# A change to a kernel

A Trainium2 kernel in Tile. Each change is traced through the code before it is run; then its result is given, and at the end why.

## The inputs

From the reference program:

~~~python
D_MODEL = 1024
BATCH = 1
SEQ = 1024
DEPTH = 2
CHUNK = 64
D_BRANCH = 768
N_BRANCH = 3
CONV_K = 31
GMLP_BLOCK = 128
GMLP_HEADS = 4
GMLP_HD = D_BRANCH // GMLP_HEADS
POOL_WINDOWS = (2, 4, 8, 16)
POOL_GROUPS = 4
POOL_GD = D_BRANCH // POOL_GROUPS
D_FF = 2 * D_MODEL
FFN_K = 3
EPS = 1e-6
OFF_CONV = 0
OFF_GMLP = 2 * D_BRANCH
OFF_POOL = 4 * D_BRANCH
OFF_GATE = 5 * D_BRANCH
N_IN = 5 * D_BRANCH + N_BRANCH * D_MODEL
kernel_name = "hybrid_conv_gmlp_pool_encoder"
_first_inputs = setup_inputs
_narrow_inputs = setup_inputs
~~~

The reference program's inputs, by name, type and shape:

~~~text
x: float32 [1, 1024, 1024]
attn_norm_g: float32 [2, 1024]
w_in: float32 [2, 1024, 6912]
b_in: float32 [2, 6912]
conv_w: float32 [2, 31, 768]
conv_ln_g: float32 [2, 768]
conv_ln_b: float32 [2, 768]
conv_proj: float32 [2, 768, 1024]
gmlp_ln_g: float32 [2, 768]
gmlp_ln_b: float32 [2, 768]
gmlp_ws: float32 [2, 4, 128, 128]
gmlp_bs: float32 [2, 4, 128]
gmlp_proj: float32 [2, 768, 1024]
pool_w: float32 [2, 4, 192, 192]
pool_scale: float32 [2, 768]
pool_proj: float32 [2, 768, 1024]
w_out: float32 [2, 1024, 1024]
ffn_norm_g: float32 [2, 1024]
w_up: float32 [2, 1024, 4096]
ffn_conv_w: float32 [2, 3, 4096]
w_down: float32 [2, 2048, 1024]
final_norm_g: float32 [1024]
~~~

## The kernel

This version passes the check below.

~~~python
from contextlib import ExitStack
import concourse.bass as bass
import concourse.tile as tile
from concourse import mybir
from concourse._compat import with_exitstack
from concourse.masks import make_identity
F32 = mybir.dt.float32
F32R = mybir.dt.float32r
AF = mybir.ActivationFunctionType
ALU = mybir.AluOpType
P = 128
D = 1024
S = 1024
L = 2
H = 512
NH = S // H
DB = 768
KD = D // P
KB = DB // P
DFF = 2048
KF = DFF // P
CONV_K = 31
WINDOWS = (2, 4, 8, 16)
HEADS = 4
HD = DB // HEADS
BLK = 128
CHUNK = 64
NB = H // BLK
EPS = 1e-6
AHEAD, RAW_AHEAD = 3, 2
SUM_AHEAD = 9
S2_AHEAD, REST_AHEAD = 14, 7
N_SLOTS, N_TT, N_S, N_RAW, N_SPLIT = 37, 6, 8, 5, 5
PUMP = (1.4, 3, 5)
WU = 1024
POOL_PAIRS = [
    (k, m)
    for m in range(KB)
    for k in range(KB)
    if set(range(k * P // HD, ((k + 1) * P - 1) // HD + 1))
    & set(range(m * P // HD, ((m + 1) * P - 1) // HD + 1))
]
NPP = len(POOL_PAIRS)
N_GLU, N_V, N_U, N_ZP, N_GATE = 12, 6, 6, 6, 24
T_GLU = 0
T_V = T_GLU + N_GLU
T_U = T_V + N_V
T_ZP = T_U + N_U
T_GATE = T_ZP + N_ZP
T_PROJ = T_GATE + N_GATE
T_MIX = T_PROJ + 24
T_OUT = T_MIX + 2
T_UP = T_OUT + KD
T_DOWN = T_UP + 2 * KF
N_TILES = T_DOWN + 2 * KD
C_BA, C_BB, C_BU, C_BP, C_BG, C_BV = 0, 6, 12, 18, 24, 48
C_CW = 54
C_CLG = C_CW + KB * CONV_K
C_CLB = C_CLG + KB
C_GLG = C_CLB + KB
C_GLB = C_GLG + KB
C_PS = C_GLB + KB
C_NG = C_PS + KB
C_FG = C_NG + KD
C_FC = C_FG + KD
C_LAST = C_FC + 3 * 2 * KF
N_PAR = C_LAST + KD
GATE_BLOCKS = [("gate", j) for j in range(N_GATE // 2)]
IN_BLOCKS = (
    [("glu", 0), ("v", 0), ("v", 1), ("zp", 0)]
    + [("glu", 1), ("v", 2), ("zp", 1), ("u", 0)]
    + [("glu", 2), ("zp", 2), ("u", 1), ("u", 2)]
    + [("glu", 3)] + GATE_BLOCKS[0:3]
    + [("glu", 4)] + GATE_BLOCKS[3:6]
    + [("glu", 5)] + GATE_BLOCKS[6:12]
)
EARLY = 4
KEEP = 4
def in_tiles(kind, j):
    if kind == "glu":
        return T_GLU + 2 * j + 1, T_GLU + 2 * j
    t = {"v": T_V, "u": T_U, "zp": T_ZP, "gate": T_GATE}[kind] + 2 * j
    return t, t + 1
@with_exitstack
def encoder(ctx: ExitStack, tc: tile.TileContext, xt, wts, par, bs, wst, cnt, out):
    nc = tc.nc
    const = ctx.enter_context(tc.tile_pool(name="const", bufs=1))
    lay = ctx.enter_context(tc.tile_pool(name="lay", bufs=1))
    up = ctx.enter_context(tc.tile_pool(name="up", bufs=N_SLOTS))
    wp = ctx.enter_context(tc.tile_pool(name="wp", bufs=1))
    sm = ctx.enter_context(tc.tile_pool(name="sm", bufs=4))
    dp = ctx.enter_context(tc.tile_pool(name="dp", bufs=1, space=bass.MemoryType.DRAM))
    pm = ctx.enter_context(tc.tile_pool(name="pm", bufs=6, space=bass.MemoryType.PSUM))
    pst = ctx.enter_context(tc.tile_pool(name="pst", bufs=2, space=bass.MemoryType.PSUM))
    def slot(name):
        return up.tile([P, 2, H], F32R, tag="u", name=name)
    def wide(name):
        return up.tile([P, S], F32, tag="u", name=name)
    def temp(name):
        return wp.tile([P, H], F32, tag="t", name=name, bufs=N_TT)
    def load_tile(name):
        return wp.tile([P, H], F32, tag="s", name=name, bufs=N_S)
    def half(h):
        return slice(h * H, (h + 1) * H)
    parts = [const.tile([P, N_PAR], F32, name=f"par_{l}") for l in range(L)]
    ones = const.tile([P, P], F32, name="ones")
    nc.gpsimd.memset(ones, 1.0)
    ones_r = const.tile([P, P], F32R, name="ones_r")
    nc.vector.tensor_copy(ones_r, ones)
    ident = const.tile([P, P], F32, name="ident")
    make_identity(nc, ident)
    mhalf = const.tile([P, NB], F32, name="mhalf")
    nc.gpsimd.memset(mhalf, -0.5)
    cnt_sb = const.tile([P, KB, 16], F32, name="cnt_sb")
    raw_units, operands, prepares = [], [], []
    def unit(l, t, c0, c1):
        raw_units.append((l, t, c0, c1))
        return len(raw_units) - 1
    def plan_plain(l, t, c0, c1):
        operands.append(("raw", (l, t, c0), [unit(l, t, c0, c1)]))
    def plan_first(l, ta):
        for j in range(2):
            operands.append(("raw", (l, ta, j * H), [unit(l, ta, j * H, (j + 1) * H)]))
    def plan_second(l, ta, tb, early):
        prepares.append((
            len(operands) - (S2_AHEAD if early else SUM_AHEAD),
            prepare_early if early else prepare, (l, ta, tb),
        ))
        operands.append(("s2", (l, ta, tb), []))
    def plan_rest(l, ta, tb, early):
        key = (l, ta, tb)
        if early:
            prepares.append((len(operands) - REST_AHEAD, prepare_rest, key))
        operands.append(("s3", key, []))
        operands.append(("s1", key, []))
        operands.append(("raw", (l, tb, H), [unit(l, tb, H, 2 * H)]))
        operands.append(("s4", key, []))
    def plan_blocks(l, pairs):
        for ta, _ in pairs[:EARLY]:
            plan_first(l, ta)
        for ta, tb in pairs[:EARLY]:
            plan_second(l, ta, tb, True)
        for n, (ta, tb) in enumerate(pairs):
            if n >= EARLY:
                plan_first(l, ta)
                plan_second(l, ta, tb, False)
            plan_rest(l, ta, tb, n < EARLY)
    raws, sums, split = {}, {}, {}
    state = {"raw": 0, "split": 0, "used": 0, "dma": None, "credit": 0}
    def load_to(n):
        while state["raw"] < min(n, len(raw_units)):
            i = state["raw"]
            l, t, c0, c1 = raw_units[i]
            w = wp.tile([P, H], F32, tag="raw", name=f"raw_{i}", bufs=N_RAW)
            ins = nc.sync.dma_start(w[:, : c1 - c0], wts[l, t, :, c0:c1])
            state["dma"] = ins.ins
            raws[i] = (w, c1 - c0)
            state["raw"] += 1
    def reload(dst, src):
        with tc.issue_after(state["dma"]):
            nc.sync.dma_start(dst, src)
    def quarters(key):
        l, ta, tb = key
        return [wts[l, t, :, c : c + H] for t in (ta, tb) for c in (0, H)]
    def begin(name, first):
        s = load_tile(name)
        state["dma"] = nc.sync.dma_start(s, first).ins
        return s
    def more(s, *others):
        for o in others:
            nc.gpsimd.dma_start(s, o, accum_op=ALU.add)
        return s
    def prepare(key):
        a11, a12, a21, a22 = quarters(key)
        n = f"{key[0]}_{key[1]}"
        s1, s2 = begin(f"s1_{n}", a21), begin(f"s2_{n}", a11)
        s3, s4 = begin(f"s3_{n}", a11), begin(f"s4_{n}", a12)
        more(s1, a22)
        more(s2, s1)
        more(s3, a21)
        more(s4, s2)
        for k, s in (("s1", s1), ("s2", s2), ("s3", s3), ("s4", s4)):
            sums[k, key] = s
    def prepare_early(key):
        a11, _, a21, a22 = quarters(key)
        sums["s2", key] = more(begin(f"s2_{key[0]}_{key[1]}", a11), a21, a22)
    def prepare_rest(key):
        a11, a12, a21, a22 = quarters(key)
        n = f"{key[0]}_{key[1]}"
        s1, s3, s4 = begin(f"s1_{n}", a21), begin(f"s3_{n}", a11), begin(f"s4_{n}", a12)
        more(s1, a22)
        more(s3, a21)
        more(s4, a11, s1)
        for k, s in (("s1", s1), ("s3", s3), ("s4", s4)):
            sums[k, key] = s
    for l in range(L):
        plan_blocks(l, [in_tiles(*b) for b in IN_BLOCKS])
        for i in range(4):
            t, n = T_MIX + i // 2, NPP // 2 * P
            plan_plain(l, t, *((0, H) if i % 2 == 0 else (H, n)))
        for br in (2, 1, 0):
            for d in range(KD):
                plan_plain(l, T_PROJ + br * KD + d, 0, H)
                plan_plain(l, T_PROJ + br * KD + d, H, KB * P)
        for h in range(NH):
            for m in range(KD):
                for j in range(2):
                    plan_plain(l, T_OUT + m, j * H, (j + 1) * H)
        plan_blocks(l, [(T_UP + 2 * i, T_UP + 2 * i + 1) for i in range(KF)])
        for h in range(NH):
            if l + 1 == L and h + 1 == NH:
                continue
            for m in range(KD):
                for kh in range(2):
                    for j in range(2):
                        plan_plain(l, T_DOWN + kh * KD + m, j * H, (j + 1) * H)
    for kh in (0, 1, 1):
        for m in range(KD):
            for j in range(2):
                plan_plain(L - 1, T_DOWN + kh * KD + m, j * H, (j + 1) * H)
    def split_to(n):
        while state["split"] < min(n, len(operands)):
            i = state["split"]
            kind, key, ids = operands[i]
            cols = H
            if kind == "raw":
                load_to(ids[0] + 1)
                src, cols = raws[ids[0]]
            else:
                src = sums.pop((kind, key))
            s = wp.tile([P, 2, H], F32R, tag="split", name=f"split_{i}", bufs=N_SPLIT)
            nc.scalar.copy(s[:, 0, :cols], src[:, :cols])
            nc.vector.tensor_tensor(
                s[:, 1, :cols], src[:, :cols], s[:, 0, :cols].bitcast(F32), op=ALU.subtract
            )
            split[i] = s
            state["split"] += 1
    later = []
    def operand(kind, key):
        i = state["used"]
        assert operands[i][:2] == (kind, key), (operands[i], kind, key)
        state["used"] += 1
        while prepares and prepares[0][0] <= i:
            _, make, what = prepares.pop(0)
            make(what)
        split_to(i + 1 + AHEAD)
        ids = [k for o in operands[i : i + 1 + AHEAD] for k in o[2]]
        load_to(max(ids, default=-1) + 1 + RAW_AHEAD)
        if later and i >= 4:
            later.pop(0)()
        return split.pop(i)
    background = []
    def pump(n):
        state["credit"] = state["credit"] + n if background else 0
        while state["credit"] >= 1 and background:
            job = background.pop(0)
            try:
                next(job)
                state["credit"] -= 1
                background.insert(1, job)
            except StopIteration:
                pass
    def drain():
        while background:
            pump(1000)
    def mms(ps, w, acts, first, last, cols=slice(0, H), at=0, again=False):
        n = len(acts)
        for k, a in enumerate(acts):
            wsl = slice(at + k * P, at + (k + 1) * P)
            for j, (i0, i1) in enumerate(((0, 0), (0, 1), (1, 0))):
                nc.tensor.matmul(
                    ps[:, cols], w[:, i0, wsl], a[:, i1, cols],
                    start=first and k == 0 and j == 0,
                    stop=last and k == n - 1 and j == 2,
                    skip_group_check=again,
                )
    def halves(u, f):
        nc.scalar.copy(u[:, 0], f)
        nc.vector.tensor_tensor(u[:, 1], f, u[:, 0].bitcast(F32), op=ALU.subtract)
    def split_slot(name, f):
        u = slot(name)
        halves(u, f)
        return u
    def whole_of(u):
        return u[:, 1].bitcast(F32)
    def halves_of(u):
        nc.scalar.copy(u[:, 0], whole_of(u))
        nc.vector.tensor_tensor(u[:, 1], whole_of(u), u[:, 0].bitcast(F32), op=ALU.subtract)
    def add(o, a, b, op=ALU.add):
        nc.vector.tensor_tensor(o, a, b, op=op)
    class Block:
        def __init__(self, l, ta, tb, ops, name):
            self.l, self.ta, self.tb, self.ops, self.name = l, ta, tb, ops, name
            self.z = None
        def first(self):
            self.z = wide(f"z1_{self.name}")
            self.run = pm.tile([P, H], F32, tag="mm", name=f"run_{self.name}")
            w = operand("raw", (self.l, self.ta, 0))
            mms(self.run, w, self.ops["B11"], True, True)
            p1 = temp(f"p1_{self.name}")
            nc.scalar.copy(p1, self.run)
            ps = pm.tile([P, H], F32, tag="mm", name=f"c11_{self.name}")
            w = operand("raw", (self.l, self.ta, H))
            mms(ps, w, self.ops["B21"], True, True)
            add(self.z[:, half(0)], ps, p1)
        def second(self):
            key = (self.l, self.ta, self.tb)
            mms(self.run, operand("s2", key), self.ops["T2"], False, True, again=True)
            self.u2 = temp(f"u2_{self.name}")
            nc.scalar.copy(self.u2, self.run)
        def rest(self, dst21, dst22, n_pump=0):
            key, ops, run, u2 = (self.l, self.ta, self.tb), self.ops, self.run, self.u2
            ps = pm.tile([P, H], F32, tag="mm", name=f"c21_{self.name}")
            mms(ps, operand("s3", key), ops["T3"], True, True)
            p7 = temp(f"p7_{self.name}")
            nc.scalar.copy(p7, ps)
            pump(n_pump)
            mms(run, operand("s1", key), ops["T1"], False, True, again=True)
            add(dst22, p7, run, ALU.subtract)
            pump(n_pump)
            mms(ps, operand("raw", (self.l, self.tb, H)), ops["T4"], False, True, again=True)
            add(dst21, ps, u2, ALU.subtract)
            pump(n_pump)
            mms(run, operand("s4", key), ops["B22"], False, True, again=True)
            pump(n_pump)
            return run
    def rsqrt_sums(ss, c0, nc_, n, name):
        nb = nc_ // P
        st = pst.tile([P, H], F32, tag="st", name=f"st_{name}")
        for b in range(nb):
            nc.tensor.matmul(
                st[:, b : b + 1], ss[:, c0 + b * P : c0 + (b + 1) * P], ones[:, 0:1],
                start=True, stop=True,
            )
        var = sm.tile([P, NB], F32, tag="var", name=f"var_{name}")
        nc.vector.tensor_scalar(var[:, :nb], st[:, :nb], 1.0 / n, EPS, op0=ALU.mult, op1=ALU.add)
        rs = sm.tile([P, NB], F32, tag="rs", name=f"rs_{name}")
        nc.gpsimd.tensor_tensor(rs[:, :nb], var[:, :nb], mhalf[:, :nb], op=ALU.pow)
        rp = sm.tile([P, 2, NB], F32R, tag="rp", name=f"rp_{name}")
        nc.vector.tensor_copy(rp[:, 0, :nb], rs[:, :nb])
        nc.vector.tensor_tensor(
            rp[:, 1, :nb], rs[:, :nb], rp[:, 0, :nb].bitcast(F32), op=ALU.subtract
        )
        dg = wp.tile([P, 2, H], F32R, tag="dg", name=f"dg_{name}", bufs=1)
        for j in range(2):
            nc.vector.tensor_tensor(
                dg[:, j, :nc_].rearrange("p (b t) -> p b t", t=P),
                ident[:, None, :].broadcast_to([P, nb, P]),
                rp[:, j, :nb].bitcast(F32)[:, :, None].broadcast_to([P, nb, P]),
                op=ALU.mult,
            )
        return dg, nc_
    def rsqrt_rows(parts_of, name):
        dg, nc_ = parts_of
        r = pst.tile([P, H], F32, tag="st", name=f"r_{name}")
        for j in range(2):
            nc.tensor.matmul(r[:, :nc_], ones_r, dg[:, j, :nc_], start=j == 0, stop=j == 1)
        return r
    x_dram = [dp.tile([P, KD, S], F32, name=f"x_{i}") for i in range(2 * L)]
    def x_load(src, h, name, gated=True):
        xq = []
        for j in range(4):
            t = up.tile([P, 2, H], F32, tag="u", name=f"x_{name}_{j}")
            s = src[:, j::4, half(h)]
            if gated:
                reload(t, s)
            else:
                nc.sync.dma_start(t, s)
            xq.append(t)
        return xq
    def x_part(xq, k):
        return xq[k % 4][:, k // 4]
    def square(sq, xq, k, cols, name):
        s = temp(f"sq_{name}_{k}")
        nc.scalar.activation(s[:, cols], x_part(xq, k)[:, cols], AF.Square)
        if sq is None:
            return s
        add(sq[:, cols], sq[:, cols], s[:, cols])
        return sq
    def normed_tile(xq, r, l, col, k):
        f = x_part(xq, k)
        nc.vector.scalar_tensor_tensor(
            f, f, parts[l][:, col + k : col + k + 1], r, op0=ALU.mult, op1=ALU.mult
        )
    def normed(xq, r, l, col):
        for k in range(KD):
            normed_tile(xq, r, l, col, k)
    def first_operands(xq, name):
        ops = {"B11": [], "B21": []}
        for key, s in (("B11", 0), ("B21", 1)):
            for j in range(4):
                u = slot(f"{key}_{name}_{j}")
                halves(u, xq[j][:, s])
                ops[key].append(u)
        return ops
    def start_phase(l, col, x0, x1, sq1, name, ops, blocks, late):
        at = 2 if late else 1
        for b in blocks[:at]:
            b.first()
        rows = rsqrt_sums(sq1, 0, H, D, f"{name}_1")
        blocks[at].first()
        r = rsqrt_rows(rows, f"{name}_1")
        for b in blocks[at + 1 :]:
            b.first()
        t3 = []
        ops["T2"] = []
        for j in range(4):
            b11, b12, b22 = x_part(x0, j), x_part(x1, j), x_part(x1, j + 4)
            for k in (j, j + 4):
                normed_tile(x1, r, l, col, k)
            t3.append(temp(f"t3_{name}_{j}"))
            add(t3[j], b12, b22, ALU.subtract)
            add(b12, b11, b12, ALU.subtract)
            add(b11, t3[j], b11, ALU.subtract)
            ops["T2"].append(split_slot(f"T2_{name}_{j}", b11))
        ops["T3"] = [split_slot(f"T3_{name}_{j}", t3[j]) for j in range(4)]
        for b in blocks:
            b.second()
        ops["T1"] = [split_slot(f"T1_{name}_{j}", x_part(x1, j)) for j in range(4)]
        ops["T4"] = []
        for j in range(4):
            b21 = x_part(x0, j + 4)
            add(b21, b21, x_part(x0, j))
            ops["T4"].append(split_slot(f"T4_{name}_{j}", b21))
        ops["B22"] = [split_slot(f"B22_{name}_{j}", x_part(x1, j + 4)) for j in range(4)]
    layer = {}
    def load_constants(l):
        ws = lay.tile([P, HEADS, BLK], F32, tag="ws", name=f"ws_{l}")
        bst = load_tile(f"bs_{l}")
        nc.sync.dma_start(ws, wst[l])
        nc.gpsimd.memset(ws[CHUNK:, :, :CHUNK], 0.0)
        nc.sync.dma_start(
            bst[:, : HEADS * BLK], bs[l : l + 1, :].broadcast_to([P, HEADS * BLK])
        )
        rowsum = pst.tile([P, H], F32, tag="st", name=f"rowsum_{l}")
        nc.tensor.matmul(rowsum, ones, ws.rearrange("p h i -> p (h i)"), start=True, stop=True)
        q = lay.tile([P, KB, BLK], F32, tag="q", name=f"q_{l}")
        for c in range(KB):
            for lo, hi, hd in head_ranges(c):
                nc.vector.scalar_tensor_tensor(
                    q[lo:hi, c, :],
                    rowsum[lo:hi, hd * BLK : (hd + 1) * BLK],
                    parts[l][lo:hi, C_GLB + c : C_GLB + c + 1],
                    bst[lo:hi, hd * BLK : (hd + 1) * BLK],
                    op0=ALU.mult,
                    op1=ALU.add,
                )
        layer[l] = (ws, q)
    def head_ranges(c):
        r = []
        at = c * P
        while at < (c + 1) * P:
            hd = at // HD
            end = min((hd + 1) * HD, (c + 1) * P)
            r.append((at - c * P, end - c * P, hd))
            at = end
        return r
    def mixer_in(l, x0, x1, sq1, ops):
        pr = parts[l]
        tag = f"{l}"
        d = {
            "gate": [dp.tile([P, S], F32, name=f"gate_{l}_{i}") for i in range(N_GATE)],
            "conv": [dp.tile([P, S], F32, name=f"convd_{l}_{i}") for i in range(KB)],
            "pooled": [],
            "csum": dp.tile([P, S], F32, name=f"csumd_{l}"),
            "bn": lay.tile([P, S // BLK, KB, 6], F32, tag="bn", name=f"bn_{l}"),
            "u": [dp.tile([P, S], F32, name=f"ud_{l}_{i}") for i in range(KB)],
            "v": dp.tile([P, S // BLK, DB], F32, name=f"vd_{l}"),
            "pool": [dp.tile([P, NH, 2, H], F32, name=f"poold_{l}_{i}") for i in range(KB)],
        }
        def col(c):
            return pr[:, c : c + 1]
        conv_sum = []
        def conv_taps(i, ain):
            acc = wide(f"conv_{tag}_{i}")
            w0 = C_CW + i * CONV_K + CONV_K - 1
            nc.scalar.activation(acc, ain, AF.Copy, bias=0.0, scale=col(w0))
            for k in range(1, CONV_K):
                nc.vector.scalar_tensor_tensor(
                    acc[:, k:], ain[:, : S - k], col(w0 - k), acc[:, k:],
                    op0=ALU.mult, op1=ALU.add,
                )
                yield
            nc.sync.dma_start(d["conv"][i], acc)
            if i == 0:
                conv_sum.append(acc)
                return
            total = wide(f"csum_{tag}_{i}")
            add(total, conv_sum.pop(), acc)
            conv_sum.append(total)
            if i == KB - 1:
                nc.sync.dma_start(d["csum"], total)
            yield
        def pool_windows(i, z):
            s = z
            for step in range(4):
                w = 1 << step
                lo = min([a for a, _, g in head_ranges(i) if WINDOWS[g] > w], default=None)
                if lo is None:
                    break
                n = wide(f"win_{tag}_{i}_{step}")
                nc.scalar.copy(n[lo:, :w], s[lo:, :w])
                add(n[lo:, w:], s[lo:, w:], s[lo:, : S - w])
                if not all(WINDOWS[g] > w for _, _, g in head_ranges(i)):
                    nc.scalar.copy(n[:lo], s[:lo])
                s = n
                yield
            hd = sm.tile([P, 16], F32, tag="head", name=f"head_{tag}_{i}")
            nc.vector.tensor_tensor(hd, s[:, :16], cnt_sb[:, i, :], op=ALU.mult)
            nc.vector.tensor_tensor(hd, hd, z[:, :16], op=ALU.subtract)
            nc.vector.scalar_tensor_tensor(
                s, s, cnt_sb[:, i, 15:16], z, op0=ALU.mult, op1=ALU.subtract
            )
            nc.scalar.copy(s[:, :16], hd)
            yield
            for h in range(NH):
                u = slot(f"pooled_{tag}_{i}_{h}")
                halves(u, s[:, half(h)])
                nc.sync.dma_start(d["pool"][i][:, h], u.bitcast(F32))
                yield
        def pointwise(z, ps, func, bias):
            if ps is None:
                nc.scalar.activation(z, z, func, bias=col(bias))
            else:
                nc.scalar.activation(z[:, half(0)], z[:, half(0)], func, bias=col(bias))
                nc.scalar.activation(z[:, half(1)], ps, func, bias=col(bias))
        def transposed(c, z):
            vt = wide(f"vt_{tag}_{c}")
            for g in range(2):
                ps = pst.tile([P, H], F32, tag="st", name=f"vt_{tag}_{c}_{g}")
                for b in range(4):
                    at = (g * 4 + b) * BLK
                    nc.tensor.transpose(ps[:, b * BLK : (b + 1) * BLK], z[:, at : at + BLK], ident)
                nc.scalar.copy(vt[:, half(g)], ps)
            nc.sync.dma_start(
                d["v"][:, :, c * P : (c + 1) * P], vt.rearrange("p (b c) -> p b c", c=P)
            )
            for b in range(S // BLK):
                nc.vector.bn_stats(d["bn"][:, b, c, :], vt[:, b * BLK : (b + 1) * BLK])
                if b % 4 == 3:
                    yield
        def block(n):
            kind, j = IN_BLOCKS[n]
            return Block(l, *in_tiles(kind, j), ops, f"{kind}_{tag}_{j}")
        def rest(n, b, n_pump):
            kind, j = IN_BLOCKS[n]
            z1, z2 = b.z, wide(f"z2_{b.name}")
            ps = b.rest(z2[:, half(0)], z2[:, half(1)], n_pump)
            if kind == "glu":
                pointwise(z1, ps, AF.Sigmoid, C_BB + j)
                nc.vector.scalar_tensor_tensor(
                    z2, z2, col(C_BA + j), z1, op0=ALU.add, op1=ALU.mult
                )
                background.append(conv_taps(j, z2))
                return
            func, bias = {
                "v": (AF.Gelu_apprx_tanh, C_BV), "u": (AF.Gelu_apprx_tanh, C_BU),
                "zp": (AF.Identity, C_BP), "gate": (AF.Sigmoid, C_BG),
            }[kind]
            pointwise(z1, ps, func, bias + 2 * j)
            pointwise(z2, None, func, bias + 2 * j + 1)
            for i, z in enumerate((z1, z2)):
                c = 2 * j + i
                if kind == "v":
                    background.append(transposed(c, z))
                elif kind == "zp":
                    background.append(pool_windows(c, z))
                else:
                    nc.sync.dma_start(d[kind][c], z)
        blocks = [block(n) for n in range(EARLY)]
        start_phase(l, C_NG, x0, x1, sq1, f"m_{l}", ops, blocks, l == 0)
        for n in range(len(IN_BLOCKS)):
            if n >= EARLY:
                b = block(n)
                b.first()
                if n == len(IN_BLOCKS) - 1:
                    for _ in range(3):
                        load_pooled(l, d)
                pump(PUMP[0])
                b.second()
                pump(PUMP[0])
            else:
                b = blocks[n]
            rest(n, b, PUMP[0])
            if n == 4:
                load_constants(l)
        return d
    def load_pooled(l, d):
        i = len(d["pooled"])
        d["pooled"].append([])
        for h in range(NH):
            u = slot(f"pooled_{l}_{i}_{h}_b")
            reload(u.bitcast(F32), d["pool"][i][:, h])
            d["pooled"][i].append(u)
    def mixer_out(l, d, x_src, x_dst):
        pr = parts[l]
        tag = f"{l}"
        ws, q = layer[l]
        def col(c):
            return pr[:, c : c + 1]
        pooled = d["pooled"]
        def needed(m):
            return max(k for k, mm in POOL_PAIRS if mm == m)
        mixed = [[None] * KB for _ in range(NH)]
        wm = {}
        per = NPP // 2
        def mix_weights(n):
            t, at = n // per, n % per * P
            key = (l, T_MIX + t, at // H * H)
            if key not in wm:
                wm[key] = operand("raw", key)
            return wm[key], at % H
        for m in range(KB):
            mine = [n for n, (_, mm) in enumerate(POOL_PAIRS) if mm == m]
            while len(pooled) <= needed(min(m + 1, KB - 1)):
                load_pooled(l, d)
            for h in range(NH):
                ps = pm.tile([P, H], F32, tag="mm", name=f"mix_{tag}_{m}_{h}")
                for n in mine:
                    w, at = mix_weights(n)
                    mms(ps, w, [pooled[POOL_PAIRS[n][0]][h]], n == mine[0], n == mine[-1], at=at)
                u = slot(f"mixed_{tag}_{m}_{h}")
                nc.scalar.activation(u[:, 0], ps, AF.Copy, bias=0.0, scale=col(C_PS + m))
                nc.vector.scalar_tensor_tensor(
                    u[:, 1], ps, col(C_PS + m), u[:, 0].bitcast(F32),
                    op0=ALU.mult, op1=ALU.subtract,
                )
                mixed[h][m] = u
            pump(1)
        us = [[None] * KB for _ in range(NH)]
        def spatial(h):
            v = []
            for b in range(NB):
                t = wide(f"v_{tag}_{h}_{b}")
                reload(t[:, :DB], d["v"][:, h * NB + b, :])
                v.append(t)
                yield
            mv = sm.tile([P, NB, 2], F32, tag="mv", name=f"mv_{tag}_{h}")
            for b in range(NB):
                nc.vector.bn_aggr(mv[:, b, :], d["bn"][:, h * NB + b])
            yield
            rv = sm.tile([P, NB], F32, tag="rv", name=f"rv_{tag}_{h}")
            nc.vector.tensor_scalar(rv, mv[:, :, 1], EPS, None, op0=ALU.add)
            nc.gpsimd.tensor_tensor(rv, rv, mhalf, op=ALU.pow)
            nm = sm.tile([P, NB], F32, tag="nm", name=f"nm_{tag}_{h}")
            nc.vector.scalar_tensor_tensor(nm, mv[:, :, 0], -1.0, rv, op0=ALU.mult, op1=ALU.mult)
            for b in range(NB):
                nc.scalar.activation(
                    v[b][:, :DB], v[b][:, :DB], AF.Identity,
                    bias=nm[:, b : b + 1], scale=rv[:, b : b + 1],
                )
            yield
            for c in range(KB):
                u = load_tile(f"uf_{tag}_{h}_{c}")
                reload(u, d["u"][c][:, half(h)])
                sv = pm.tile([P, H], F32, tag="mm", name=f"sv_{tag}_{h}_{c}")
                for b in range(NB):
                    for lo, hi, hd in head_ranges(c):
                        nc.tensor.matmul(
                            sv[lo:hi, b * BLK : (b + 1) * BLK],
                            v[b][:, c * P + lo : c * P + hi],
                            ws[:, hd, :],
                            start=True,
                            stop=True,
                        )
                t = temp(f"svf_{tag}_{h}_{c}")
                nc.vector.scalar_tensor_tensor(
                    t.rearrange("p (b i) -> p b i", i=BLK),
                    sv.rearrange("p (b i) -> p b i", i=BLK),
                    col(C_GLG + c),
                    q[:, c : c + 1, :].broadcast_to([P, NB, BLK]),
                    op0=ALU.mult,
                    op1=ALU.add,
                )
                nc.vector.tensor_tensor(t, t, u, op=ALU.mult)
                us[h][c] = slot(f"us_{tag}_{h}_{c}")
                halves(us[h][c], t)
                yield
        a = [[None] * KB for _ in range(NH)]
        def conv_norm():
            conv = []
            acc = wide(f"csum_{tag}_b")
            reload(acc, d["csum"])
            for i in range(KB):
                c = wide(f"convn_{tag}_{i}")
                reload(c, d["conv"][i])
                conv.append(c)
            yield
            for h in range(NH):
                sl = half(h)
                mean = pst.tile([P, H], F32, tag="st", name=f"mean_{tag}_{h}")
                nc.tensor.matmul(mean, ones, acc[:, sl], start=True, stop=True)
                sq = None
                for i in range(KB):
                    nc.vector.scalar_tensor_tensor(
                        conv[i][:, sl], mean, -1.0 / DB, conv[i][:, sl], op0=ALU.mult, op1=ALU.add
                    )
                    s = temp(f"csq_{tag}_{h}_{i}")
                    nc.scalar.activation(s, conv[i][:, sl], AF.Square)
                    if sq is None:
                        sq = s
                    else:
                        add(sq, sq, s)
                    yield
                dg = rsqrt_sums(sq, 0, H, DB, f"c_{tag}_{h}")
                yield
                r = rsqrt_rows(dg, f"c_{tag}_{h}")
                for i in range(KB):
                    c = conv[i][:, sl]
                    nc.vector.tensor_tensor(c, c, r, op=ALU.mult)
                    s = temp(f"csg_{tag}_{h}_{i}")
                    nc.scalar.activation(
                        s, c, AF.Sigmoid, bias=col(C_CLB + i), scale=col(C_CLG + i)
                    )
                    nc.scalar.activation(
                        c, c, AF.Identity, bias=col(C_CLB + i), scale=col(C_CLG + i)
                    )
                    nc.vector.tensor_tensor(c, c, s, op=ALU.mult)
                    a[h][i] = slot(f"a_{tag}_{h}_{i}")
                    halves(a[h][i], c)
                    yield
        yacc = [wide(f"yacc_{tag}_{k}") for k in range(KD)]
        y = [[None] * KD for _ in range(NH)]
        def branch(br, acts, n_pump):
            for k in range(KD):
                t = T_PROJ + br * KD + k
                w = [operand("raw", (l, t, 0)), operand("raw", (l, t, H))]
                for h in range(NH):
                    gt = load_tile(f"gt_{tag}_{br}_{k}_{h}")
                    reload(gt, d["gate"][br * KD + k][:, half(h)])
                    ps = pm.tile([P, H], F32, tag="mm", name=f"ph_{tag}_{br}_{k}_{h}")
                    mms(ps, w[0], acts[h][:4], True, False)
                    mms(ps, w[1], acts[h][4:], False, True)
                    ya = yacc[k][:, half(h)]
                    if br == 2:
                        nc.vector.tensor_tensor(ya, ps, gt, op=ALU.mult)
                    else:
                        nc.vector.tensor_tensor(gt, ps, gt, op=ALU.mult)
                        if br == 1:
                            add(ya, ya, gt)
                        else:
                            add(gt, ya, gt)
                            y[h][k] = slot(f"y_{tag}_{h}_{k}")
                            halves(y[h][k], gt)
                    pump(n_pump)
        for h in range(NH):
            background.insert(h, spatial(h))
        branch(2, mixed, PUMP[1])
        drain()
        background.append(conv_norm())
        branch(1, us, PUMP[2])
        drain()
        branch(0, a, 0)
        def out_half(h, hook):
            xq = x_load(x_src, h, f"o_{l}_{h}")
            sq = None
            for m in range(KD):
                ps = pm.tile([P, H], F32, tag="mm", name=f"po_{tag}_{m}_{h}")
                for j in range(2):
                    w = operand("raw", (l, T_OUT + m, j * H))
                    mms(ps, w, y[h][j * 4 : j * 4 + 4], j == 0, j == 1)
                xm = x_part(xq, m)
                add(xm, ps, xm)
                nc.sync.dma_start(x_dst[:, m, half(h)], xm)
                sq = square(sq, xq, m, slice(0, H), f"f_{l}_{h}")
                if m == 0 and hook is not None:
                    hook()
            return xq, sq
        x0, sq0 = out_half(0, None)
        ops = {}
        def hook():
            ops.update(first_half(l, C_FG, x0, sq0, f"f_{l}"))
        x1, sq1 = out_half(1, hook)
        return x0, x1, sq1, ops
    def first_half(l, col, x0, sq0, name):
        normed(x0, rsqrt_rows(rsqrt_sums(sq0, 0, H, D, f"{name}_0"), f"{name}_0"), l, col)
        return first_operands(x0, name)
    def ffn(l, x0, x1, sq1, ops, x_src, x_dst):
        pr = parts[l]
        tag = f"{l}"
        hd = [dp.tile([P, S], F32, name=f"hd_{l}_{i}") for i in range(KF)]
        kept = {}
        def block(i):
            return Block(l, T_UP + 2 * i, T_UP + 2 * i + 1, ops, f"up_{tag}_{i}")
        def conv3(z, ch, name):
            w0 = C_FC + 3 * ch + 2
            acc = wide(name)
            nc.scalar.activation(acc, z, AF.Copy, bias=0.0, scale=pr[:, w0 : w0 + 1])
            for k in (1, 2):
                nc.vector.scalar_tensor_tensor(
                    acc[:, k:], z[:, : S - k], pr[:, w0 - k : w0 - k + 1], acc[:, k:],
                    op0=ALU.mult, op1=ALU.add,
                )
            return acc
        def rest(i, b):
            z1, z2 = b.z, wide(f"upv_{tag}_{i}")
            ps = b.rest(z2[:, half(0)], z2[:, half(1)], 2)
            nc.scalar.copy(z1[:, half(1)], ps)
            g = conv3(z1, 2 * i, f"upcg_{tag}_{i}")
            nc.scalar.activation(g, g, AF.Gelu_apprx_tanh)
            val = conv3(z2, 2 * i + 1, f"upcv_{tag}_{i}")
            nc.vector.tensor_tensor(val, g, val, op=ALU.mult)
            queue = nc.gpsimd if i >= KF - 3 else nc.sync
            if i < KF - KEEP:
                queue.dma_start(hd[i], val)
            else:
                queue.dma_start(hd[i][:, half(1)], val[:, half(1)])
                kept[i] = slot(f"h_{tag}_{i}_kept")
                halves(kept[i], val[:, half(0)])
        def load_h(i, h):
            u = slot(f"h_{tag}_{i}_{h}")
            reload(whole_of(u), hd[i][:, half(h)])
            return u
        def splits(us):
            for u in us:
                halves_of(u)
                yield
        def acts_of(h):
            hh = []
            for i in range(KF):
                if h == 0 and i < len(early):
                    hh.append(early[i])
                elif h == 0 and i in kept:
                    hh.append(kept[i])
                else:
                    hh.append(load_h(i, h))
                    halves_of(hh[i])
            return hh
        blocks = [block(i) for i in range(EARLY)]
        start_phase(l, C_FG, x0, x1, sq1, f"f_{l}", ops, blocks, False)
        for i in range(KF):
            if i >= EARLY:
                b = block(i)
                b.first()
                if i == KF - 1:
                    early = [load_h(k, 0) for k in range(8)]
                    background.append(splits(early))
                b.second()
            else:
                b = blocks[i]
            rest(i, b)
        drain()
        last = l + 1 == L
        def down(h, hh, xq, khs, cols, hook, store, sq, hook_at=0):
            for m in range(KD):
                ps = pm.tile([P, H], F32, tag="mm", name=f"pd_{tag}_{m}_{h}_{khs[0]}_{cols.start}")
                for kh in khs:
                    for j in range(2):
                        w = operand("raw", (l, T_DOWN + kh * KD + m, j * H))
                        at = kh * 8 + j * 4
                        mms(ps, w, hh[at : at + 4], (kh, j) == (khs[0], 0),
                            (kh, j) == (khs[-1], 1), cols)
                xm = x_part(xq, m)[:, cols]
                add(xm, ps[:, cols], xm)
                if store:
                    if x_dst is not None:
                        nc.sync.dma_start(x_dst[:, m, half(h)], xm)
                    sq = square(sq, xq, m, cols, f"n_{l}_{h}_{cols.start}")
                if m == hook_at and hook is not None:
                    hook()
            return sq
        whole, left, right = slice(0, H), slice(0, H // 2), slice(H // 2, H)
        hh0 = acts_of(0)
        x0 = x_load(x_src, 0, f"d_{l}_0")
        hh = []
        sq0 = down(0, hh0, x0, (0, 1), whole, lambda: hh.extend(acts_of(1)), True, None, 1)
        x1 = x_load(x_src, 1, f"d_{l}_1")
        if not last:
            nxt = {}
            def hook():
                nxt.update(first_half(l + 1, C_NG, x0, sq0, f"m_{l + 1}"))
            sq1 = down(1, hh, x1, (0, 1), whole, hook, True, None)
            return x0, x1, sq1, nxt
        down(1, hh, x1, (0,), whole, lambda: finish(x0, sq0, 0, whole), False, None)
        sqa = down(1, hh, x1, (1,), left, None, True, None)
        sqb = down(1, hh, x1, (1,), right, lambda: finish(x1, sqa, 1, left), True, None)
        finish(x1, sqb, 1, right)
    def finish(xq, sq, h, cols):
        name = f"fin_{h}_{cols.start}"
        w = cols.stop - cols.start
        r = rsqrt_rows(rsqrt_sums(sq, cols.start, w, D, name), name)
        each = H // w
        for k in range(0, KD, each):
            f = temp(f"{name}_{k}")
            fv = f.rearrange("p (j t) -> p j t", t=w)
            for j in range(each):
                nc.scalar.activation(
                    fv[:, j], x_part(xq, k + j)[:, cols], AF.Copy, bias=0.0,
                    scale=parts[0][:, C_LAST + k + j : C_LAST + k + j + 1],
                )
            nc.vector.tensor_tensor(
                fv, fv, r[:, None, :w].broadcast_to([P, each, w]), op=ALU.mult
            )
            nc.sync.dma_start(out[:, k : k + each, h * H + cols.start : h * H + cols.stop], fv)
    x0 = x_load(xt, 0, "i_0", gated=False)
    nc.sync.dma_start(parts[0], par[0])
    load_to(3)
    x1 = x_load(xt, 1, "i_1", gated=False)
    warm = sm.tile([P, 1], F32, tag="warm", name="warm", bufs=1)
    nc.scalar.activation(warm, ones[:, 0:1], AF.Sigmoid)
    sq0 = sq1 = None
    for k in range(KD):
        sq0 = square(sq0, x0, k % 2 * 4 + k // 2, slice(0, H), "m_0_0")
    ops = first_half(0, C_NG, x0, sq0, "m_0")
    for k in range(KD):
        sq1 = square(sq1, x1, k % 2 * 4 + k // 2, slice(0, H), "m_0_1")
    later.append(lambda: nc.sync.dma_start(cnt_sb, cnt))
    for l in range(1, L):
        later.append(lambda l=l: nc.sync.dma_start(parts[l], par[l]))
    for l in range(L):
        x_src = xt if l == 0 else x_dram[2 * l - 1]
        d = mixer_in(l, x0, x1, sq1, ops)
        x0, x1, sq1, ops = mixer_out(l, d, x_src, x_dram[2 * l])
        if l + 1 < L:
            x0, x1, sq1, ops = ffn(l, x0, x1, sq1, ops, x_dram[2 * l], x_dram[2 * l + 1])
        else:
            ffn(l, x0, x1, sq1, ops, x_dram[2 * l], None)
def _arrays(inputs):
    import numpy as np
    g = {k: np.asarray(v) for k, v in inputs.items()}
    f32 = np.float32
    xt = np.ascontiguousarray(g["x"][0].T.reshape(KD, P, S).transpose(1, 0, 2))
    wts = np.zeros((L, N_TILES, P, WU), f32)
    def tiles(w, n_k, n_c):
        k, n = w.shape
        r = w.reshape(k // (n_k * P), n_k, P, n // n_c, n_c).transpose(3, 0, 2, 1, 4)
        return r.reshape(n // n_c, k // (n_k * P), P, n_k * n_c)
    for l in range(L):
        w = tiles(g["w_in"][l], KD, P)[:, 0]
        wts[l, T_GLU : T_V : 2] = w[0:6]
        wts[l, T_GLU + 1 : T_V : 2] = w[6:12]
        wts[l, T_U:T_ZP] = w[12:18]
        wts[l, T_V:T_U] = w[18:24]
        wts[l, T_ZP:T_GATE] = w[24:30]
        wts[l, T_GATE:T_PROJ] = w[30:54]
        for br, name in enumerate(("conv_proj", "gmlp_proj", "pool_proj")):
            wts[l, T_PROJ + br * KD : T_PROJ + (br + 1) * KD, :, : KB * P] = tiles(g[name][l], KB, P)[:, 0]
        full = np.zeros((DB, DB), f32)
        for i in range(HEADS):
            full[i * HD : (i + 1) * HD, i * HD : (i + 1) * HD] = g["pool_w"][l, i]
        for n, (k, m) in enumerate(POOL_PAIRS):
            t, at = T_MIX + n // (NPP // 2), n % (NPP // 2) * P
            wts[l, t, :, at : at + P] = full[k * P : (k + 1) * P, m * P : (m + 1) * P]
        wts[l, T_OUT:T_UP] = tiles(g["w_out"][l], KD, P)[:, 0]
        wu = tiles(g["w_up"][l], KD, P)[:, 0]
        wts[l, T_UP : T_DOWN : 2] = wu[:KF]
        wts[l, T_UP + 1 : T_DOWN : 2] = wu[KF:]
        wts[l, T_DOWN:] = tiles(g["w_down"][l], KD, P).transpose(1, 0, 2, 3).reshape(2 * KD, P, WU)
    def chan(vec):
        return vec.reshape(-1, P).T
    par = np.zeros((L, P, N_PAR), f32)
    for l in range(L):
        b = chan(g["b_in"][l])
        par[l, :, C_BA : C_BA + 6] = b[:, 0:6]
        par[l, :, C_BB : C_BB + 6] = b[:, 6:12]
        par[l, :, C_BU : C_BU + 6] = b[:, 12:18]
        par[l, :, C_BP : C_BP + 6] = b[:, 24:30]
        par[l, :, C_BG : C_BG + 24] = b[:, 30:54]
        par[l, :, C_BV : C_BV + 6] = b[:, 18:24]
        cw = g["conv_w"][l].reshape(CONV_K, KB, P).transpose(2, 1, 0)
        par[l, :, C_CW : C_CLG] = cw.reshape(P, KB * CONV_K)
        par[l, :, C_CLG:C_CLB] = chan(g["conv_ln_g"][l])
        par[l, :, C_CLB:C_GLG] = chan(g["conv_ln_b"][l])
        par[l, :, C_GLG:C_GLB] = chan(g["gmlp_ln_g"][l])
        par[l, :, C_GLB:C_PS] = chan(g["gmlp_ln_b"][l])
        par[l, :, C_PS:C_NG] = chan(g["pool_scale"][l])
        par[l, :, C_NG:C_FG] = chan(g["attn_norm_g"][l])
        par[l, :, C_FG:C_FC] = chan(g["ffn_norm_g"][l])
        fw = g["ffn_conv_w"][l].reshape(3, 2, KF, P).transpose(3, 2, 1, 0)
        par[l, :, C_FC:C_LAST] = fw.reshape(P, 3 * 2 * KF)
        par[l, :, C_LAST:] = chan(g["final_norm_g"])
    bs = np.ascontiguousarray(g["gmlp_bs"].reshape(L, HEADS * BLK))
    wst = np.ascontiguousarray(g["gmlp_ws"].transpose(0, 3, 1, 2))
    width = np.asarray(WINDOWS)[np.arange(DB) // HD].reshape(KB, P).T
    cnt = (1.0 / np.minimum(np.arange(16)[None, None, :] + 1, width[:, :, None])).astype(f32)
    return {
        "xt": xt, "wts": wts, "par": par, "bs": bs, "wst": wst,
        "cnt": np.ascontiguousarray(cnt),
    }
def kernel(**inputs):
    import numpy as np
    import concourse.bacc as bacc
    from concourse.bass_utils import run_bass_kernel_spmd
    arrays = _arrays(inputs)
    nc = bacc.Bacc(
        "TRN2", target_bir_lowering=False, num_devices=1, dynamic_dma_scratch_size=1024
    )
    args = [
        nc.dram_tensor(f"in_{n}_dram", a.shape, mybir.dt.from_np(a.dtype), kind="ExternalInput").ap()
        for n, a in arrays.items()
    ]
    args.append(nc.dram_tensor("out_0_dram", (P, KD, S), F32, kind="ExternalOutput").ap())
    with tile.TileContext(nc) as tc:
        encoder(tc, *args)
    r = run_bass_kernel_spmd(nc, [{f"in_{n}_dram": a for n, a in arrays.items()}], core_ids=[0])
    o = r.results[0]["out_0_dram"]
    return np.ascontiguousarray(o.transpose(2, 1, 0).reshape(1, S, D))
~~~

## The check

Each version is built for the chip and then run in the instruction-level simulator with its race detector on. The run must end, and the outputs must be finite and agree with the reference within bounds. A version can fail by a data race, a semaphore race, a deadlock, NaN or inf, wrong values, a read of memory that it has not written, or a refusal by the build. The simulator fills memory that was never written with NaN and refuses most reads of bytes that still belong to an earlier tile. Tile gives a tile its slot at its first write; tiles of one tag take their slots in the order in which the code first writes them, while other ready work may be reordered; a deadlock over slots is found when the kernel is built.

## Change 1, to the kernel above

~~~diff
--- before.py
+++ after.py
@@ -31,7 +31,8 @@
 SUM_AHEAD = 9
 S2_AHEAD, REST_AHEAD = 14, 7
 N_SLOTS, N_TT, N_S, N_RAW, N_SPLIT = 37, 6, 8, 5, 5
-PUMP = (1.4, 3, 5)
+PUMP = (1.4, 5, 5)
+LAST_PUMP = 1.8
 WU = 1024
 POOL_PAIRS = [
     (k, m)
@@ -146,7 +147,7 @@
                 plan_second(l, ta, tb, False)
             plan_rest(l, ta, tb, n < EARLY)
     raws, sums, split = {}, {}, {}
-    state = {"raw": 0, "split": 0, "used": 0, "dma": None, "credit": 0}
+    state = {"raw": 0, "split": 0, "used": 0, "dma": None, "credit": 0, "pow": None}
     def load_to(n):
         while state["raw"] < min(n, len(raw_units)):
             i = state["raw"]
@@ -167,8 +168,11 @@
         state["dma"] = nc.sync.dma_start(s, first).ins
         return s
     def more(s, *others):
-        for o in others:
-            nc.gpsimd.dma_start(s, o, accum_op=ALU.add)
+        with ExitStack() as order:
+            if state["pow"] is not None:
+                order.enter_context(tc.issue_after(state["pow"]))
+            for o in others:
+                nc.gpsimd.dma_start(s, o, accum_op=ALU.add)
         return s
     def prepare(key):
         a11, a12, a21, a22 = quarters(key)
@@ -335,7 +339,9 @@
         var = sm.tile([P, NB], F32, tag="var", name=f"var_{name}")
         nc.vector.tensor_scalar(var[:, :nb], st[:, :nb], 1.0 / n, EPS, op0=ALU.mult, op1=ALU.add)
         rs = sm.tile([P, NB], F32, tag="rs", name=f"rs_{name}")
-        nc.gpsimd.tensor_tensor(rs[:, :nb], var[:, :nb], mhalf[:, :nb], op=ALU.pow)
+        state["pow"] = nc.gpsimd.tensor_tensor(
+            rs[:, :nb], var[:, :nb], mhalf[:, :nb], op=ALU.pow
+        ).ins
         rp = sm.tile([P, 2, NB], F32R, tag="rp", name=f"rp_{name}")
         nc.vector.tensor_copy(rp[:, 0, :nb], rs[:, :nb])
         nc.vector.tensor_tensor(
@@ -571,17 +577,18 @@
         start_phase(l, C_NG, x0, x1, sq1, f"m_{l}", ops, blocks, l == 0)
         for n in range(len(IN_BLOCKS)):
             if n >= EARLY:
+                rate = PUMP[0] if n < len(IN_BLOCKS) - 6 else LAST_PUMP
                 b = block(n)
                 b.first()
                 if n == len(IN_BLOCKS) - 1:
                     for _ in range(3):
                         load_pooled(l, d)
-                pump(PUMP[0])
+                pump(rate)
                 b.second()
-                pump(PUMP[0])
+                pump(rate)
             else:
-                b = blocks[n]
-            rest(n, b, PUMP[0])
+                b, rate = blocks[n], PUMP[0]
+            rest(n, b, rate)
             if n == 4:
                 load_constants(l)
         return d
@@ -745,9 +752,10 @@
                     pump(n_pump)
         for h in range(NH):
             background.insert(h, spatial(h))
+        background.append(conv_norm())
         branch(2, mixed, PUMP[1])
-        drain()
-        background.append(conv_norm())
+        while any(u is None for half_ in us for u in half_):
+            pump(1)
         branch(1, us, PUMP[2])
         drain()
         branch(0, a, 0)
@@ -815,15 +823,15 @@
             for u in us:
                 halves_of(u)
                 yield
-        def acts_of(h):
+        def first_acts():
             hh = []
             for i in range(KF):
-                if h == 0 and i < len(early):
+                if i < len(early):
                     hh.append(early[i])
-                elif h == 0 and i in kept:
+                elif i in kept:
                     hh.append(kept[i])
                 else:
-                    hh.append(load_h(i, h))
+                    hh.append(load_h(i, 0))
                     halves_of(hh[i])
             return hh
         blocks = [block(i) for i in range(EARLY)]
@@ -856,14 +864,18 @@
                     if x_dst is not None:
                         nc.sync.dma_start(x_dst[:, m, half(h)], xm)
                     sq = square(sq, xq, m, cols, f"n_{l}_{h}_{cols.start}")
-                if m == hook_at and hook is not None:
+                if hook is not None and hook_at in (m, None):
                     hook()
             return sq
         whole, left, right = slice(0, H), slice(0, H // 2), slice(H // 2, H)
-        hh0 = acts_of(0)
+        hh0 = first_acts()
         x0 = x_load(x_src, 0, f"d_{l}_0")
         hh = []
-        sq0 = down(0, hh0, x0, (0, 1), whole, lambda: hh.extend(acts_of(1)), True, None, 1)
+        def two_more():
+            for i in range(len(hh), min(len(hh) + 2, KF)):
+                hh.append(load_h(i, 1))
+                halves_of(hh[i])
+        sq0 = down(0, hh0, x0, (0, 1), whole, two_more, True, None, None)
         x1 = x_load(x_src, 1, f"d_{l}_1")
         if not last:
             nxt = {}
~~~

### Trace

1. Hunks in order.
 - Constants: `PUMP[1]` goes from 3 to 5, and `LAST_PUMP = 1.8` is new. `N_SLOTS` stays 37.
 - `state` gains `"pow"`.
 - `more`: the accumulating DMAs on gpsimd get an edge from the last `pow` (tag "s").
 - `rsqrt_sums`: stores that `pow` instruction.
 - `mixer_in`: blocks 21..26 pump at 1.8 (background jobs).
 - `mixer_out`: `conv_norm()` is queued before `branch(2, ...)`. The first `drain()` becomes a loop that waits only for `us` (tag "u", DRAM `csum` and `conv`).
 - `ffn`: `acts_of` becomes `first_acts`. `down` may call its hook at every m, and `two_more` loads two h tiles per call (tag "u").

2. `more` and `pow`. `state["pow"]` starts as None and is guarded. It then holds an instruction already traced, so each new edge runs from earlier code to later code on the same engine. The `pow` depends on `var`, whose matmuls and squares are also earlier in the code. Can an edge point backwards? No, because the assignment in `rsqrt_sums` precedes every `more` that reads it. The data edges of each accumulate on its `s` tile remain. Closed.

3. `ffn` hook. `hook_at in (m, None)` with `hook_at=0` is true only at m = 0, as before. With None it is true at m = 0..7. `two_more` makes tiles 0,1 at m = 0, 8,9 at m = 4 and 14,15 at m = 7, so `hh` has 16 entries before `down(1, ...)`. Live "u" tiles up to the end of the first `down`: at most 16 of `hh0`, 4 of `x0`, 16 of `hh`, which is 36 of 37. `x1` is loaded after `hh0` has had its last use. `hd[i]` was stored for half 1 of every i. Closed.

4. Does `conv_norm` read `csum` or `conv[5]` before they are written? The old `drain()` guaranteed the order, so the jobs must be counted.
 - Successful steps: `conv_taps` gives 30 for i = 0 and 31 for each of the other five, 185 in all. `transposed` gives 6 × 2 = 12. `pool_windows` gives 4+5+5+6+7+7 = 34. The sum is 231.
 - Credit in `mixer_in`: blocks 1..3 give 12 × 1.4 = 16.8, blocks 4..20 give 102 × 1.4 = 142.8, and blocks 21..26 give 36 × 1.8 = 64.8. The sum is 224.4. The queue does not empty on the way: by the end of block 20's pumps 159 steps are done, while 200 had arrived before conv job 5.
 - The mix loop adds six `pump(1)`, so 230 steps are done and one remains.
 - `pump` alternates the two front jobs, so the later jobs finish late. Conv job 5, the last one queued, holds the remaining step: the stores of `conv[5]` and `csum`.

5. Order inside `branch(2, ...)`. The list is [spatial 0, spatial 1, conv job 5, conv_norm]. Each spatial has 4 + 1 + 1 + 6 = 12 steps. After 24 steps spatial 0 stops, then spatial 1 stops, and the front is [conv job 5, conv_norm]. Conv job 5 takes its last step, which reaches `nc.sync.dma_start(d["csum"], total)` before its `yield`. Only then does `conv_norm` do `reload(acc, d["csum"])`. The read follows the write in the code, by a margin of a single step, and Tile orders the two. Closed. The pooled stores come much earlier (about step 129), before `load_pooled` at block 26.

6. "u" slots through `branch(2, ...)`, where each (k, h) pumps 5 steps. Does the live set stay within 37?
 - At entry: `mixed` is 12 tiles, used until k = 7. Conv job 5's `acc` and the previous total make 2 more. `yacc[k]` takes its slot at its first write, one per k.
 - (0,0) and (0,1): 10 steps, 8 `v` tiles, live 12+2+1+8 = 23.
 - (1,1): 20 steps, 8 `us` tiles, live 12+2+2+8+8 = 32.
 - (2,0): the peak is at spatial 1, c = 4: 12+2+3+8+10 = 35. At c = 5 the `v` tiles end. Step 25 is conv job 5's last. After it: 12 + 3 + 12 `us` = 27.
 - (2,1): the first step of `conv_norm` makes `csum_b` and six `convn` tiles: 12+3+12+7 = 34. Four square steps follow.
 - (3,0): `yacc[3]` makes 35. `conv_norm` steps 6..10 are the last two squares, the sums step, and `a[0][0]`, `a[0][1]`: 37, exactly full.
 - (3,1): steps 11..15 first write `a[0][2]`, then `a[0][3]`, `a[0][4]`, `a[0][5]`. In code order the live set would be 12 + 4 + 12 + 7 + 6 = 41.

7. Can reordered work free slots for those four tiles? Each holder in turn:
 - `csum_b` (1): its last reader is the `mean` matmul for h = 1. That needs only an "st" bank, which becomes free once the h = 0 row products are done, and these are in place. It could run ahead and release one slot, letting `a[0][2]` in.
 - `convn` (6): each is last read by `halves(a[1][i], c)`, which writes `a[1][i]`, a "u" tile after `a[0][5]`. None can go.
 - `us` (12): read by `branch(1, ...)`, up to its k = 7. Its `ph` banks come after those of branch 2. None can go early.
 - `yacc` (4) and `a`: needed until branch 0.
 - `mixed` (12): needed by the k = 7 matmuls of branch 2, examined next.

8. Can the k = 4..7 matmuls of branch 2 run while `a[0][3]` waits? Each (k, h) takes a `ph` tile from `pm`, which has `bufs=6`, and is released by `nc.vector.tensor_tensor(ya, ps, gt, op=ALU.mult)`. That instruction is the first write of `yacc[4]` and of the tiles after it. Those are "u" tiles written in code after `a[0][3]`, and tiles of one tag take slots in code order. So (4,0) to (6,1) fill the six banks at most, and the tiles for (7,0) and (7,1) find none. The `mixed` tiles are never released.

 The cycle: `a[0][3]` waits for a slot; `mixed` waits for the k = 7 matmuls; those wait for banks; the banks wait for `yacc[4]`; `yacc[4]` waits behind `a[0][3]`. The `ph` tiles are of one tag too and take slots in code order, which offers no way round.

9. Does this count agree with the version that passes? There `conv_norm` starts in branch 1, after the last use of `mixed`. Live: 8 `yacc` + 12 `us` + 7 + 6 `a[0]` = 33. For h = 1, `csum_b` is gone and each `convn` ends as its `a[1][i]` is filled, so the peak remains 33, under 37. The same model closes the old code and refuses the new one.

10. Weighing. The DRAM order of `csum` holds by one step, the new edges point forward, and the FFN change fits in 36 slots. The fault is the early start of `conv_norm` while all 12 `mixed` tiles live: 41 tiles against 37 slots, of which only one can be recovered by reordering. It is met in layer 0 on every schedule that keeps slot order within a tag. The forecast is a deadlock over the "u" slots, found when the kernel is built.

Verdict before the run: it deadlocks (chance of passing: 6 in 100).

### Result

The version deadlocked.

~~~text
DeadlockException: Deadlock detected!
Tile ph_0_2_7_0_5672 (needed by I-5673, InstMatmult from kernel.py::275) is waiting for a slot of tag 'mm' of pool 'pm' (bufs=6); all of that tag's slots are held by ph_0_2_4_0_5424, ph_0_2_4_1_5466, ph_0_2_5_0_5548, ph_0_2_5_1_5586, ph_0_2_6_0_5618, ph_0_2_6_1_5640.
Tile a_0_0_3_5388 (needed by I-5389, InstTensorCopy from kernel.py::282) is waiting for a slot of tag 'u' of pool 'up' (bufs=37); all of that tag's slots are held by a_0_0_0_5342, a_0_0_1_5350, a_0_0_2_5380, convn_0_0_5250, convn_0_1_5252, convn_0_2_5254, convn_0_3_5256, convn_0_4_5258, convn_0_5_5260, mixed_0_0_0_4700, mixed_0_0_1_4710, mixed_0_1_0_4729, mixed_0_1_1_4742, mixed_0_2_0_4761, mixed_0_2_1_4771, mixed_0_3_0_4791, mixed_0_3_1_4801, mixed_0_4_0_4820, mixed_0_4_1_4833, mixed_0_5_0_4844, mixed_0_5_1_4854, us_0_0_0_5006, us_0_0_1_5036, us_0_0_2_5088, us_0_0_3_5114, us_0_0_4_5176, us_0_ [cut]
Tile split_212_5714 (needed by I-5715, InstTensorCopy from kernel.py::236) is waiting for a slot of tag 'split' of pool 'wp' (bufs=5); all of that tag's slots are held by split_207_5541, split_208_5606, split_209_5611, split_210_5660, split_211_5665.
Tile gt_0_1_0_0_5724 (needed by I-5725, InstDMACopy from kernel.py::162) is waiting for a slot of tag 's' of pool 'wp' (bufs=8); all of that tag's slots are held by gt_0_2_4_0_5422, gt_0_2_4_1_5464, gt_0_2_5_0_5546, gt_0_2_5_1_5584, gt_0_2_6_0_5616, gt_0_2_6_1_5638, gt_0_2_7_0_5670, gt_0_2_7_1_5692.
Tile raw_109_5778 (needed by I-5779, InstDMACopy from kernel.py::156) is waiting for a slot of tag 'raw' of pool 'wp' (bufs=5); all of that tag's slots are held by raw_104_5663, raw_105_5668, raw_106_5717, raw_107_5722, raw_108_5773.
If the tiles on a line above must be live at the same time, raise bufs= for their tag or give some of them another tag.
  line 1005, in kernel: with tile.TileContext(nc) as tc:
~~~

## Trying a fix

Steps 6 to 8 found it: `a_0_0_3` waits for 'u' among 37 with `mixed_0_*` live, and `ph_0_2_7_0` for six 'mm' banks held by `ph_0_2_4_0` to `ph_0_2_6_1`. The early `background.append(conv_norm())` is the fault; it must follow `branch(2, ...)`.

~~~diff
--- before.py
+++ after.py
@@ -753,8 +753,8 @@
         for h in range(NH):
             background.insert(h, spatial(h))
-        background.append(conv_norm())
         branch(2, mixed, PUMP[1])
         while any(u is None for half_ in us for u in half_):
             pump(1)
+        background.append(conv_norm())
         branch(1, us, PUMP[2])
         drain()
~~~

Branch 2 offers 80 steps to the 25 queued, so `us` and the `csum` store are complete in code before `conv_norm` is queued. Its "u" peak stays 35, then 8 `yacc` + 12 `us` + 12 `mixed` make 32. Branch 1 peaks at 33, as in the passing version. The faster spatial steps and the FFN's count of up to 36 of 37 slots are the remaining risks; layer 1 and the FFN may hide a fault not yet reached. Chance of passing: 87 in 100.

The patched version passed the check.

The run confirms that queuing `conv_norm` after branch 2 cures the fault for the check; the patched version was not run on a chip. It gives up that overlap, and the `while any` loop then finds nothing to do, but `PUMP[1]` stays 5. "it must follow `branch(2, ...)`" is too strong. If `conv_norm` is queued just before k = 7 of branch 2, its first tiles come after the first write of `yacc[7]`, when the six `mixed[0]` tiles have had their last use: 6 `mixed` + 8 `yacc` + 12 `us` + 7 make 33. That placement is only counted, not built. Started as early as in change 1, the six `convn` tiles alone would bring the count at `yacc[6]` to 12 + 7 + 12 + 6 = 37, exactly full; `csum_b` has had its last use in code order by then. The try's 32 is an upper bound: `mixed[0]` ends before `yacc[7]` is written, so the count in code order is 31 at `yacc[6]`. No hunk was tested alone.

## Why change 1 failed

The deciding rule, slots of a tag in first-write order, comes from the check's description. Before the change, `background.append(conv_norm())` stood after `branch(2, ...)` and `drain()`, so in code order every `mixed` tile had had its last use before the job wrote its first tile. Nothing of `conv_norm` could stand in front of a `yacc` tile, and branch 2 could always free its banks.

On a chip. The build stops while the instructions are being ordered, so no program exists and nothing reaches a chip.

The trace in hindsight. Steps 6 to 8 decided it: the full point, the live count, the single recoverable slot and the held banks agree with the printed part of the message, whose list of "u" holders is cut.

One detail is false. Step 7 says the bank "becomes free once the h = 0 row products are done". `pst` has `bufs=2`: the `mean` tile for h = 1 can take the bank of the earlier `st` tile while `r` keeps the other. The conclusion that `csum_b` frees is right.

The step counts recount correctly (231, 224.4, 230). Step 5's ordering of `csum` by one step is not settled by the failing build, and the patched version does not test it either, because there the store comes long before `conv_norm` is queued. The patched version keeps the edits of steps 2 and 3 and passes, so their conclusions stand in the check, though neither was tested alone.

To carry over. When a background job is started earlier so that it overlaps another phase, add up the live tiles of each shared tag in first-write order, and check whether the tiles it must wait for are freed only by instructions that themselves wait, directly or through slots of another tag, for a tile that comes later in that tag.
